# A change to a kernel

A Trainium2 kernel in raw Bass. Each change is traced through the code before it is run; then its result is given, and at the end why.

## The inputs

From the reference program:

~~~python
D_MODEL = 1024
BATCH = 1
SEQ = 1024
DEPTH = 1
CTX_LEN = 256
GRID_W = 64
EXPAND = 2
D_INNER = EXPAND * D_MODEL
D_FOURIER = D_INNER // 4
FOURIER_GROUP = 64
N_FOURIER_GROUPS = D_FOURIER // FOURIER_GROUP
D_SSD = D_INNER - D_FOURIER
SSD_HEAD_DIM = 64
N_SSD_HEADS = D_SSD // SSD_HEAD_DIM
N_BC_GROUPS = 4
HEADS_PER_GROUP = N_SSD_HEADS // N_BC_GROUPS
D_STATE = 128
CONV_K = 3
CONV_CH = D_SSD + 2 * N_BC_GROUPS * D_STATE
CHUNK = 128
D_PROJ = 2 * D_FOURIER + D_SSD + CONV_CH + 2 * N_SSD_HEADS
PROJ_SPLITS = (D_FOURIER, 2 * D_FOURIER, 2 * D_FOURIER + D_SSD, 2 * D_FOURIER + D_SSD + CONV_CH)
EPS = 1e-6
CHUNK_2 = 64
Q_BLOCK = 128
HEAD_DIM = 64
N_HEADS_FOX = 8
N_HEADS_DSA = 8
IDX_HEADS = 8
IDX_DIM = 64
TOPK_MAX = 256
ROPE_THETA = 10000.0
N_GROUPS = 4
EXPERTS_PER_GROUP = 8
N_EXPERTS = N_GROUPS * EXPERTS_PER_GROUP
TOP_K_INNER = 2
D_EXPERT = 512
W_FOX = N_HEADS_FOX * HEAD_DIM
W_DSA = N_HEADS_DSA * HEAD_DIM
_drawn_inputs = setup_inputs
def setup_inputs(seed=0):
    out = dict(first_inputs(seed))
    for name, value in second_inputs(seed + 1).items():
        if name != "x":
            out[name + "_2"] = value
    return out
def setup_inputs(seed=0):
    import zlib
    import numpy as np
    out = dict(_drawn_inputs(seed))
    spreads = {}
    factors = {'ctx': 8.0,
     'c_ctx': 8.0,
     'norm_w': 2.689,
     'conv_b': 5.427,
     'd_skip': 4.883,
     'ssd_norm_w': 3.558,
     'b_fourier': 8.0,
     'ada_b_2': 3.384,
     'norm1_g_2': 6.25,
     'norm2_g_2': 3.134,
     'b_gate_2': 8.0,
     'qn_fox_2': 8.0,
     'kn_fox_2': 8.0,
     'qn_dsa_2': 8.0,
     'kn_dsa_2': 8.0,
     'router_b_grp_2': 7.9,
     'router_b_exp_2': 8.0}
    for name, (base, spread) in spreads.items():
        noise = np.random.default_rng([zlib.crc32(name.encode()), seed]).standard_normal(out[name].shape)
        drawn = base * np.exp(spread * noise) if base else spread * noise
        out[name] = __import__('jax').numpy.asarray(drawn.astype(out[name].dtype))
    for name, factor in factors.items():
        out[name] = (out[name] * factor).astype(out[name].dtype)
    return out
~~~

## The kernel

This version passes the check below. Parts that the changes do not touch are left out, as marked.

~~~python
import numpy as np
import concourse.bass as bass
from concourse import mybir
from contextlib import ExitStack
F32, R32, I32 = mybir.dt.float32, mybir.dt.float32r, mybir.dt.int32
U32 = mybir.dt.uint32
ALU, ACT, AX = mybir.AluOpType, mybir.ActivationFunctionType, mybir.AxisListType
D, SEQ, CTX, P, KD = 1024, 1024, 256, 128, 8
NT, NC = SEQ // P, CTX // P
TOK = SEQ + CTX
DF, DS, NBC, NST = 512, 1536, 4, 128
NH, HP, HG = 24, 64, 6
# ... lines 13 to 16 left out
C_ID, C_LE, C_GE, C_GT, C_LT, C_ONE = range(6)
COLS2 = 4816
C_FQ, C_FK, C_FV, C_FL, C_DQ, C_DK, C_DV, C_IQ, C_IK, C_IW, C_GF = 0, 512, 1024, 1536, 1544, 2056, 2120, 2184, 2696, 2760, 2768
TOPK, NAH, HD = 256, 8, 64
DONE = -3e38
NE, NG, EG, DE = 32, 4, 8, 512
# ... lines 23 to 30 left out
        self.sem, self.unit, self.n = sem, unit, 0
    def up(self):
        self.n += 1
        return self.sem, self.unit
    def at(self, k):
        assert k > 0
        return self.sem, k * self.unit
    def now(self):
        return self.sem, self.n * self.unit
# ... lines 40 to 42 left out
        self.pe, self.dve, self.act, self.pool, self.sp = nc.tensor, nc.vector, nc.scalar, nc.gpsimd, nc.sync
        self.retired, self.clears = [], 0
        self.arrived, self.cleared = nc.alloc_semaphore("stage_left"), nc.alloc_semaphore("semaphores_cleared")
        self.bank = ctx.enter_context(nc.psum_tensor("banks", [P, 8, 512], F32))
# ... lines 47 to 56 left out
class Stage:
    def __init__(self, core, until=None):
        self.core, self.stack, self.signals = core, ExitStack(), []
        self.until = until or (core.pe, core.dve, core.act, core.pool, core.sp)
    def sb(self, name, shape, dt=F32, **where):
        return self.stack.enter_context(self.core.nc.sbuf_tensor(name, shape, dt, **where))
    def both(self, name, shape, **where):
# ... lines 64 to 66 left out
    def sem(self, name, unit=1):
        s = self.core.nc.alloc_semaphore(name)
        self.signals.append(Signal(s, unit))
        return self.signals[-1]
# ... lines 71 to 78 left out
        core = self.core
# ... lines 80 to 87 left out
def over(ap, axis, n):
    a = ap.unsqueeze(axis)
    shape = list(a.shape)
    shape[axis] = n
    return a.to_broadcast(shape)
# ... lines 93 to 98 left out
def products(pe, out, pairs, start=True, stop=True):
    for n, (a, b) in enumerate(pairs):
        last = pe.matmul(out, a, b, start=start and n == 0, stop=stop and n == len(pairs) - 1)
    return last
def three(ah, al, bh, bl):
    return [(ah, bh), (ah, bl), (al, bh)]
def turns(pe, pairs, ident):
    for o, a in pairs:
        last = pe.transpose(o, a, ident)
    return last
# ... lines 109 to 144 left out
        self.core, self.dram = core, dram
# ... lines 146 to 148 left out
        sp, g = self.core.sp, p - self.PIECES
# ... lines 150 to 159 left out
def front(core, dram, tables, cs, taps, ring, hh, hl, split_first):
    pe, dve, act, pool, sp = core.pe, core.dve, core.act, core.pool, core.sp
    mats, eps = tables["mats"], tables["eps"][:, 0:1]
    with Stage(core, (dve, act, pool, sp)) as s:
# ... lines 164 to 170 left out
        squared, rooted, inverted, normed, turned, copied = (s.sem("n_" + k) for k in ("squared", "rooted", "inverted", "normed", "turned", "copied"))
        summed, lined, cols_turned, flat_turned, cols_out, moded = (s.sem("n_" + k) for k in (
# ... lines 173 to 273 left out
        def lows(n):
            n0, m, _, k = parts[n]
# ... lines 276 to 295 left out
        self.core, self.ring = core, ring
        self.all = s.sb("w1", [P, 2, 2, KD, 256], R32)
        self.w = [[self.all[:, b, k] for k in range(2)] for b in range(2)]
        self.halves, self.parted, self.summed = s.sem("w1_high_done"), s.sem("w1_split"), s.sem("xbc_summed")
# ... lines 300 to 306 left out
def project_channels(core, dram, tables, taps, ring, splits, hh, hl, ready):
    pe, dve, act, pool, sp = core.pe, core.dve, core.act, core.pool, core.sp
    ident = tables["mats"][:, C_ID, :]
    w, parted, summed = splits.w, splits.parted, splits.summed
# ... lines 311 to 437 left out
def project_tokens(core, dram, tables, cs, ring, splits, hh, hl, banks_free):
    pe, dve, act, pool, sp = core.pe, core.dve, core.act, core.pool, core.sp
    win = dram["w_in"].rearrange("(k p) n -> p k n", p=P)
    with Stage(core) as s:
# ... lines 442 to 452 left out
        summed, gated, stored = s.sem("z_summed"), s.sem("z_silu_done"), [s.dma(f"z_stored{n}") for n in range(4)]
# ... lines 454 to 492 left out
        def fetch_mod(q):
            w_name, b_name, _, _, at = mods[q]
# ... lines 495 to 519 left out
        def close_mod(q):
            _, _, to, _, at = mods[q]
# ... lines 522 to 573 left out
class Transforms:
    def __init__(self, core, s, dram, tables, t, Xs, xds, H, HB):
        self.core, self.dram, self.tables, self.t, self.Xs, self.xds, self.H, self.HB = core, dram, tables, t, Xs, xds, H, HB
        half, n = SEQ // 2, NT + NC
        self.half = half
# ... lines 579 to 596 left out
        self.z_in, self.closed, self.biased, self.gated, self.stored = s.pair("f_z_in"), s.sem("f_closed"), s.sem("f_biased"), s.sem("f_gated"), s.pair("f_stored")
        self.bias, self.an = s.sb("s_bias", [P, 2 * NH]), s.sb("s_an", [P, 2 * NH])
        self.p, self.q, self.a = (s.sb("s_" + k, [P, n, 2 * NH]) for k in "pqa")
        self.rows_in, self.vec, self.sca, self.cum_summed = s.dma("s_rows_in"), s.sem("s_vec"), s.sem("s_sca"), s.sem("s_cum_summed")
# ... lines 601 to 608 left out
        sp, dram = self.core.sp, self.dram
# ... lines 610 to 619 left out
        sp, dram = self.core.sp, self.dram
# ... lines 621 to 624 left out
        dve, half, u, even = self.core.dve, self.half, self.u, self.even
# ... lines 626 to 631 left out
        pe, bank = self.core.pe, self.core.bank
# ... lines 633 to 638 left out
        act, dve, bank = self.core.act, self.core.dve, self.core.bank
# ... lines 640 to 642 left out
        pe, act, bank, half = self.core.pe, self.core.act, self.core.bank, self.half
# ... lines 644 to 649 left out
    def mix_tokens(self, j):
        pe, bank, half = self.core.pe, self.core.bank, self.half
# ... lines 652 to 658 left out
        for n in range(2):
            pairs = [(self.AC[:, k, 0, of], self.CS[:, 0, k, half * n:half + n]) for k in range(4)] + [(self.A_mid[:, of], self.edge[:, half * n:half + n])]
# ... lines 661 to 663 left out
        act, bank, b = self.core.act, self.core.bank, 1 + 2 * (j % 2)
# ... lines 665 to 671 left out
        dve, bank, half, A = self.core.dve, self.core.bank, self.half, self.A[j % 2]
# ... lines 673 to 681 left out
        sp = self.core.sp
# ... lines 683 to 687 left out
    def close(self, t):
        pe, bank = self.core.pe, self.core.bank
        if t == 0:
            pe.wait_ge(*self.w_in.at(2))
            pe.wait_ge(*self.out.at(8))
            pe.wait_ge(*self.edges_out.at(1))
        if t >= 4:
            pe.wait_ge(*self.biased.at(t - 3))
        products(pe, bank[:, 1 + t % 4, :], [(self.mT[:, k, P * t:P * t + P], self.wf[:, k, :]) for k in range(4)]).then_inc(*self.closed.up())
# ... lines 697 to 710 left out
        act, dve, vec, sca, p, q, n = self.core.act, self.core.dve, self.vec, self.sca, self.p, self.q, NT + NC
# ... lines 712 to 724 left out
        pe, act, dve, sp, vec, n, bank, mats, a = (self.core.pe, self.core.act, self.core.dve, self.core.sp, self.vec, NT + NC, self.core.bank,
                                                   self.tables["mats"], self.a)
# ... lines 727 to 747 left out
        act, dve, vec, sca, t, p, q, bank = self.core.act, self.core.dve, self.vec, self.sca, self.t, self.p, self.q, self.core.bank
        act.wait_ge(*self.cum_summed.at(1))
        dve.wait_ge(*self.cum_summed.at(1))
        for half in range(2):
# ... lines 752 to 768 left out
        sp, tile = self.core.sp, self.steps[k][0]
# ... lines 770 to 773 left out
        dve, (tile, way, _, _) = self.core.dve, self.steps[k]
# ... lines 775 to 832 left out
def state_space(core, dram, tables):
    pe, dve, act, pool, sp = core.pe, core.dve, core.act, core.pool, core.sp
    mats = tables["mats"]
    with Stage(core) as s:
# ... lines 837 to 857 left out
        rows_in, xb_in, X_in, z_in, stored = s.dma("s_norm_rows_in"), s.pair("s_xb_in"), s.pair("s_X_in"), s.dma("s_z_in"), s.pair("s_mix_stored")
        sums_in = s.pair("s_sums_in")
        cb_summed, cb_done = s.sem("cb_summed"), s.sem("cb_done")
        diffed, E_done, M_done, timed_done, off_summed, scaled, summed, gathered = (s.sem("s_" + k) for k in (
            "diffed", "E_done", "M_done", "timed", "y_off_summed", "y_off_scaled", "y_summed", "y_gathered"))
        skipped, weighed, stepping, stepped = (s.sem("s_" + k) for k in ("skipped", "weighed", "H_summed", "H_stepped"))
        vec, z_used, squared, rooted, gated = (s.sem("s_" + k) for k in ("gate_vec", "z_used", "squared", "rooted", "gated"))
        MASK = (mats[:, C_LE, :], mats[:, C_GE, :])
        N = NBC * NT
# ... lines 867 to 962 left out
        def both(n):
# ... lines 964 to 1062 left out
    def __init__(self, core, s, name, vec, rooted, sq=None):
        self.core, self.vec, self.rooted = core, vec, rooted
# ... lines 1065 to 1067 left out
        dve, act, vec, rooted = self.core.dve, self.core.act, self.vec, self.rooted
# ... lines 1069 to 1076 left out
def close_first(core, dram, tables, hh, hl, hl_raw, rows, spare, look_ahead, ahead, second):
    pe, dve, act, pool, sp = core.pe, core.dve, core.act, core.pool, core.sp
    ident = tables["mats"][:, C_ID, :]
    eps = tables["eps"][:, 0:1]
    with Stage(core) as s:
# ... lines 1082 to 1090 left out
        quarter, gated, added, vec, rooted = (s.sem("c_" + k) for k in ("quarter_summed", "gated", "added", "vec", "rooted"))
# ... lines 1092 to 1153 left out
        def close(t):
            y = h = acc[t]
            dve.wait_ge(*added.at(NT + t + 1))
            norm.rstd(y, eps)
            dve.scalar_tensor_tensor(out=x1[:], in0=y, scalar=norm.rs[:, 0:1], in1=fin, op0=ALU.mult, op1=ALU.mult).then_inc(*x1_done.up())
            sp.wait_ge(*x1_done.at(t + 1))
            sp.dma_start(dram["x1"][P * t:P * t + P, :], x1[:]).then_inc(*x1_stored.up())
            dve.wait_ge(*x1_done.at(t + 1))
            norm.rstd(x1[:], eps)
            dve.scalar_tensor_tensor(out=h, in0=x1[:], scalar=norm.rs[:, 0:1], in1=gain, op0=ALU.mult, op1=ALU.mult).then_inc(*vec.up())
            dve.wait_ge(*vec.now())
            dve.tensor_tensor(h, h, shift, ALU.add).then_inc(*h_done.up())
# ... lines 1166 to 1232 left out
def angles(core, s, dram, tables, vec, gains):
    dve, act, pool, sp = core.dve, core.act, core.pool, core.sp
    inv, posi, pos = s.sb("h_inv", [P, 32]), s.sb("h_posi", [P, NT], I32), s.sb("h_pos", [P, NT])
    cos, sin, ang, red, kk = (s.sb("h_" + k, [P, NT, 32]) for k in ("cos", "sin", "ang", "red", "kk"))
    rows_in, angles_done, scaled = s.dma("h_rows_in"), s.sem("h_angles_done"), s.sem("h_gains_done")
    sp.dma_start(inv[:], row(dram["rope_inv"])).then_inc(*rows_in.up())
    with core.nc.allow_non_contiguous_dma(reason="one position a partition"):
# ... lines 1240 to 1265 left out
        for to, table, half in zip(own, (cos, sin, cos, sin), (0, 1, 1, 0)):
# ... lines 1267 to 1271 left out
class Selection:
    def __init__(self, core, s, rows):
        self.core = core
        flat, at, self.score = flat2(rows[:]), 0, {}
# ... lines 1276 to 1318 left out
    def mark(self, g, k, tiles):
        dve, pool, done, j = self.core.dve, self.core.pool, self.done, self.groups[g][k]
        L, t, sc, need = P * (j + 1), self.bits[g][:, k:k + 1].bitcast(F32), self.score[j], self.need[g][:, k:k + 1]
        e, before = (a[:, 0:L] for a in tiles[2 * (k % 2):2 * (k % 2) + 2])
# ... lines 1323 to 1345 left out
        self.core, self.hh, self.hl, self.raw, self.raw_in = core, hh, hl, raw, raw_in
# ... lines 1347 to 1349 left out
        self.high_done, self.low_done, self.summed = s.sem("p_w_high_done"), s.sem("p_w_low_done"), s.sem("p_summed")
# ... lines 1351 to 1356 left out
        return sum(n for _, n in self.chunks[i][1])
# ... lines 1358 to 1360 left out
        sp, n = self.core.sp, 2 * i + half
# ... lines 1362 to 1364 left out
        for at, m in self.chunks[i][1]:
# ... lines 1366 to 1389 left out
        last = products(pe, self.core.bank[:, u % 4, 0:n], [p for k in ks for p in three(
            *(a[:, k, P * m:P * m + P] for a in (self.hh, self.hl)), *(a[:, k, 0:n] for a in self.w[i % 2]))], start=ks[0] == 0, stop=ks[-1] == KD - 1)
        if ks[-1] == KD - 1:
            last.then_inc(*self.summed.up())
def project_second(core, dram, tables, second, chosen, ahead):
    pe, dve, act, pool, sp = core.pe, core.dve, core.act, core.pool, core.sp
    ident, eps = tables["mats"][:, C_ID, :], tables["eps"][:, 0:1]
    with Stage(core) as s:
        o = [s.sb(f"p_o{b}", [P, 512]) for b in range(3)]
        chunks, units, width, summed, bank_read = second.chunks, second.units, second.width, second.summed, second.bank_read
# ... lines 1400 to 1402 left out
        kind = lambda u: chunks[units[u][0]][0]
# ... lines 1404 to 1419 left out
        def begin(u):
# ... lines 1421 to 1423 left out
            act.wait_ge(*summed.at(u + 1))
# ... lines 1425 to 1433 left out
            act.activation(o[b][:, 0:width(i)], src, ACT.Copy).then_inc(*evicted(act, u))
# ... lines 1435 to 1444 left out
            if k == "small":
                sp.dma_start(dram["proj"][at, C_DV:C_DV + HD], o[b][:, 72:136]).then_inc(*o_stored[b].up())
# ... lines 1447 to 1463 left out
        def normed(u):
            i, m = units[u]
            k, b = kind(u), u % 3
            if k in ("fq", "fk", "dq", "small"):
                nh = 1 if k == "small" else 8
                act.wait_ge(*vec.now())
                act.activation(sd[:, 0:nh], ss[:, 0:nh], ACT.Sqrt, bias=eps, scale=1.0 / 64).then_inc(*rooted.up())
                dve.wait_ge(*rooted.now())
                done(dve.reciprocal(rs[:, 0:nh], sd[:, 0:nh]))
                if k == "small":
                    done(dve.tensor_scalar(o[b][:, 8:72], o[b][:, 8:72], rs[:, 0:1], None, ALU.mult))
                else:
                    o_free(dve, u)
                    dve.tensor_tensor(h3(o[b][:]), h3(core.bank[:, u % 4, :]), over(rs[:], 2, 64), ALU.mult).then_inc(*evicted(dve, u))
            if k in ("dq", "iq", "small"):
                for e in (dve, pool):
                    e.wait_ge(*o_ready[u])
                    e.wait_ge(*vec.now())
                if k == "small":
                    rotate(o[b][:, 8:72], 1, m, factors["dgk"])
                    pool.wait_ge(*vec.now())
                    rotate(o[b][:, 136:200], 1, m, factors[None])
                else:
                    rotate(o[b][:], 8, m, factors["dgq" if k == "dq" else None])
                o_ready[u] = vec.now()
        def turn(u):
# ... lines 1490 to 1495 left out
            if k == "small":
                turns(pe, [(core.bank[0:64, 4 + z, 0:128], o[b][:, 8:72]), (core.bank[0:64, 4 + z, 128:256], o[b][:, 136:200])], ident).then_inc(*head_turned.up())
                src, (hi, lo) = core.bank[0:64, 4 + z, 0:256], (flat2(t)[0:64, 0:256] for t in part[z])
            else:
                turns(pe, [(core.bank[:, 4 + z, 128 * c:128 * c + 128], o[b][:, 128 * c:128 * c + 128]) for c in range(4)], ident).then_inc(*head_turned.up())
# ... lines 1501 to 1506 left out
            if gain:
                act.activation(hi, src, ACT.Copy, scale=gain[:, 0:1]).then_inc(*head_high.up())
                dve.wait_ge(*head_high.at(n + 1))
                dve.scalar_tensor_tensor(out=lo, in0=src, scalar=gain[:, 0:1], in1=hi.bitcast(F32), op0=ALU.mult, op1=ALU.subtract).then_inc(*head_low.up())
            else:
                act.activation(hi, src, ACT.Copy).then_inc(*head_high.up())
# ... lines 1513 to 1525 left out
        def gates():
# ... lines 1527 to 1546 left out
            pe.transpose(core.bank[0:64, 7, 0:128], flat(ft), ident).then_inc(*gates_summed.up())
            act.wait_ge(*gates_summed.at(2))
            act.activation(fx[0][:], core.bank[0:64, 7, 0:128], ACT.Copy).then_inc(*gates_high.up())
# ... lines 1550 to 1600 left out
        with Stage(core) as si:
            ikk, ikl = (si.sb(f"i_{k}", [2 * HD, SEQ], R32) for k in ("kk", "kl"))
            qt = [si.sb(f"i_q{b}", [2 * HD, NAH, P], R32) for b in range(2)]
# ... lines 1604 to 1606 left out
            scored, relu, vec = si.sem("i_scored"), si.sem("i_relu"), si.sem("i_vec")
# ... lines 1608 to 1613 left out
            def score(j0, h):
                for e in range(2):
                    j = j0 + e
                    L, wt, sc, n, banks = P * (j + 1), iw[:, j, h:h + 1], chosen.score[j], j - 2, flat2(core.bank[:, 4 + 2 * e:6 + 2 * e, :])
# ... lines 1618 to 1621 left out
                    for at in range(0, L, 512):
                        m = min(512, L - at)
                        last = products(pe, banks[:, at:at + m], [(qt[e][:, h, :], k[:, at:at + m]) for k in (ikk, ikl)])
                    last.then_inc(*scored.up())
                    if h == NAH - 1:
                        tile_used[n] = scored.now()
                        if n + 2 < NT - 2:
                            load_tile(n + 2)
                    act.wait_ge(*scored.now())
                    if r_free[e]:
                        act.wait_ge(*r_free[e])
                    act.activation(R[e][:, 0:L], banks[:, 0:L], ACT.Relu).then_inc(*relu.up())
                    bank_free[e] = relu.now()
                    dve.wait_ge(*relu.now())
                    if h == 0:
                        dve.tensor_scalar(sc, R[e][:, 0:L], wt, None, ALU.mult).then_inc(*vec.up())
                    else:
                        dve.wait_ge(*added[e])
                        dve.scalar_tensor_tensor(out=sc, in0=R[e][:, 0:L], scalar=wt, in1=sc, op0=ALU.mult, op1=ALU.add).then_inc(*vec.up())
                    added[e] = r_free[e] = vec.now()
                    if h == NAH - 1:
                        d = sc[:, L - P:L]
# ... lines 1644 to 1646 left out
            pool.memset(R[0][HD:2 * HD, :], 0.0).then_inc(*zeroed.up())
            dve.wait_ge(*zeroed.at(1))
            dve.tensor_scalar(ikl[HD:2 * HD, :], R[0][HD:2 * HD, :], 0.0, None, ALU.add).then_inc(*vec.up())
# ... lines 1650 to 1652 left out
            for rows in (slice(0, HD), slice(HD, 2 * HD)):
                pool.dma_start(ikk[rows, :], dram["ikT"][0]).then_inc(*keys_in.up())
            pool.dma_start(ikl[0:HD, :], dram["ikT"][1]).then_inc(*keys_in.up())
# ... lines 1656 to 1658 left out
            for u in range(GATES, len(units)):
# ... lines 1660 to 1671 left out
                if (i, m) == (len(chunks) - 1, 0):
                    for e in (dve, pool):
                        e.wait_ge(*summed.at(second.before(i)))
# ... lines 1675 to 1678 left out
def second_input(core, dram, tables, rows, chosen, ahead):
    with Stage(core) as s:
        hh = s.sb("p_high", [P, KD, SEQ], R32)
        hl_raw, hl = s.both("p_low", [P, KD, SEQ])
# ... lines 1683 to 1688 left out
        close_first(core, dram, tables, hh, hl, hl_raw, rows, raw, look_ahead, ahead, second)
        core.wait_for_cleared()
        project_second(core, dram, tables, second, chosen, ahead)
def attentions(core, dram, tables, ahead):
    with Stage(core) as s:
        rows = s.sb("c_rows", [P, 5, D])
        chosen = Selection(core, s, rows)
# ... lines 1696 to 1698 left out
        second_input(core, dram, tables, rows, chosen, ahead)
        ahead.make_more_room()
        attend(core, dram, tables, chosen, ahead)
class Ahead:
    def __init__(self, core, s, dram):
        self.core, self.s, self.dram = core, s, dram
# ... lines 1705 to 1708 left out
    def make_room(self):
        self.raw, self.low = self.s.both("m_w_low", [P, 2 * KD, D], side="right")
    def make_more_room(self):
        self.bias = self.s.sb("m_bg", [P, 2 * D], side="right")
        self.gates = self.s.sb("m_gs0", [P, 2 * D], side="right")
        self.o_raw, self.o_low = self.s.both("m_oT_low0", [P, KD, P], side="right")
# ... lines 1715 to 1727 left out
        half = self.low[:, KD * b:KD * b + KD, :].rearrange("p k n -> p (k n)")
        return [half[:, 2 * SEQ * n:2 * SEQ * n + 2 * SEQ].rearrange("p (e n) -> p e n", e=2) for n in range(4)]
    def empty_fox(self, b):
        dve, nothing = self.core.dve, self.core.zero[HD:2 * HD, :].unsqueeze(2).to_broadcast([HD, 2, SEQ])
        _, _, fkl, fq1 = self.fox_buffers(b)
        for to in (fkl, fq1):
            dve.tensor_scalar(to[HD:2 * HD, :, :], nothing, 0.0, None, ALU.add).then_inc(*self.fox_emptied.up())
        dve.wait_ge(*self.fox_emptied.now())
        dve.tensor_scalar(fq1[HD:HD + 2, :, :], nothing[0:2, :, :], 1.0, None, ALU.add).then_inc(*self.fox_emptied.up())
        self.emptied.append(self.fox_emptied.now())
    def load_fox(self, c):
        pool, dram, b, two = self.core.pool, self.dram, c % 2, slice(2 * c, 2 * c + 2)
        fkk, fq, fkl, fq1 = self.fox_buffers(b)
        for rows in (slice(0, HD), slice(HD, 2 * HD)):
            pool.dma_start(fkk[rows, :, :], dram["fkT"][two].rearrange("h d n -> d h n")).then_inc(*self.fox_in[b].up())
        pool.dma_start(fq, dram["fqT"][two].rearrange("h d n -> d h n")).then_inc(*self.fox_in[b].up())
        pool.dma_start(fkl[0:HD, :, :], dram["fkl"][two, 0:HD, :].rearrange("h d n -> d h n")).then_inc(*self.fox_in[b].up())
        pool.dma_start(fq1[0:HD, :, :], dram["fqT"][two, 0:HD, :].rearrange("h d n -> d h n")).then_inc(*self.fox_in[b].up())
        if c < 2:
            pool.wait_ge(*self.emptied[b])
        pool.dma_start(fkl[HD:HD + 2, :, :], dram["fkl"][two, HD:HD + 2, :].rearrange("h d n -> d h n")).then_inc(*self.fox_in[b].up())
    def load(self, j):
        of = self.dram[("w_proj_fox_2", "w_proj_dsa_2", "w_out_2", "w_out_2")[j // 2]].rearrange("(k p) n -> p k n", p=P)
        k = 2 * (j if j >= 4 else j % 2) - (8 if j >= 4 else 0)
        self.core.pool.dma_start(self.raw[:, 2 * j:2 * j + 2, :], of[:, k:k + 2, :]).then_inc(*self.w_in[j].up())
def attend(core, dram, tables, chosen, ahead):
    pe, dve, act, pool, sp = core.pe, core.dve, core.act, core.pool, core.sp
    ident = tables["mats"][:, C_ID, :]
    with Stage(core) as s:
# ... lines 1757 to 1772 stand in the diff
            ins.then_inc(*vec.up())
            dve.wait_ge(*vec.now())
        halves = [slice(HD * half, HD * half + HD) for half in range(2)]
        pv = dram["proj"].rearrange("(t p) n -> p t n", p=P)
        nothing = core.zero[HD:2 * HD, :].unsqueeze(2).to_broadcast([HD, 2, SEQ])
        dve.memset(far[:, :, 0:SEQ - P], 0.0).then_inc(*vec.up())
        dve.wait_ge(*chosen.masks_in.at(1))
        done(dve.tensor_copy(far[:, :, SEQ - P:SEQ], diagonals))
        tile_used = {}
        def load_tile(n):
            if n >= 2:
                pool.wait_ge(*tile_used[n - 2])
            pool.dma_start(qt[n % 2][:], dram["dqT"][:, :, P * n:P * n + P].rearrange("h d n -> d h n")).then_inc(*q_in[n % 2].up())
        bank_free = [None, None]
        logits = lambda e, L: flat2(core.bank[:, 2 * e:2 * e + 2, :])[:, 0:L]
        def dots(e, L, operands):
            if bank_free[e]:
                pe.wait_ge(*bank_free[e])
            for at in range(0, L, 512):
                m = min(512, L - at)
# ... lines 1793 to 1799 stand in the diff
            for e in range(2):
                if kind == "fox":
                    if j == NT - 1:
                        pe.wait_ge(*fox_in[b].at(6 * (c // 2 + 1)))
                        if c < 2:
                            pe.wait_ge(*ahead.emptied[b])
                    at = slice(P * j, P * j + P)
                    dots(e, L, [(fq[b][:, e, at], fkk[b][:, e, :]), (fq1[b][:, e, at], fkl[b][:, e, :])])
                else:
                    if c == 0:
# ... lines 1810 to 1813 left out
                    dots(e, L, [(qt[j % 2][:, h, :], dkk), (qt[j % 2][:, h, :], dkl)])
                score_ready[i, e] = scored.now()
            if kind == "fox" and j == 0:
                pool.wait_ge(*scored.now())
# ... lines 1818 to 1822 left out
            if kind == "dsa" and c == 3:
                tile_used[j] = scored.now()
                if j + 2 < NT:
                    load_tile(j + 2)
        def maxima(i):
            kind, j, c = pairs[i]
            L, b = P * (j + 1), i % 3
            if kind == "fox" or j < TOPK // P:
                mask = far[:, 0 if kind == "fox" else 1, SEQ - L:SEQ]
# ... lines 1832 to 1835 left out
            if i >= 3:
                dve.wait_ge(*turn_done[i - 3])
            for e in range(2):
                dve.wait_ge(*score_ready[i, e])
                dve.tensor_tensor_reduce(out=prob[b][:, e, 0:L], in0=logits(e, L), in1=mask, scale=-1.0, scalar=3.4e38, op0=ALU.add,
                                         op1=ALU.min, accum_out=nm[b][:, e:e + 1]).then_inc(*vec.up())
                max_done[i, e] = bank_free[e] = vec.now()
        def exponentials(i):
            _, j, _ = pairs[i]
            L, b = P * (j + 1), i % 3
            for e in range(2):
                act.wait_ge(*max_done[i, e])
                act.activation(prob[b][:, e, 0:L], prob[b][:, e, 0:L], ACT.Exp, bias=nm[b][:, e:e + 1], scale=-1.0,
                               accum_out=sm[b][:, e:e + 1]).then_inc(*exped.up())
            exp_done[i] = exped.now()
# ... lines 1851 to 1870 stand in the diff
                    pe.wait_ge(*turns_free[q % 2])
                turns(pe, [(core.bank[:, 4 + q % 2, 256 * (k % 2) + 128 * e:256 * (k % 2) + 128 * e + 128], prob[b][:, e, P * k:P * k + P])
                           for k in blocks for e in range(2)], ident).then_inc(*turned.up())
                act.wait_ge(*turned.now())
                if q == 0 and i >= 2:
                    act.wait_ge(*sum_done[i - 2])
                m = len(blocks)
# ... lines 1878 to 1908 stand in the diff
                ahead.load_outputs()
        sp.dma_start(fv[:], pv[:, :, C_FV:C_FV + 512]).then_inc(*values_in[0].up())
        def load_rest():
            ahead.empty_fox(1)
            dve.tensor_scalar(dkl[HD:2 * HD, :], nothing[:, 0, :], 0.0, None, ALU.add).then_inc(*vec.up())
            ahead.load_fox(1), load_tile(0), load_tile(1)
            for rows in halves:
# ... lines 1916 to 1940 stand in the diff
            chosen.fill(2 if pairs[i][0] == "fox" else 0 if pairs[i][1] < TOPK // P else 1, R)
def merge(core, dram, tables, look_ahead, ahead):
    pe, dve, act, pool, sp = core.pe, core.dve, core.act, core.pool, core.sp
    ident, eps = tables["mats"][:, C_ID, :], tables["eps"][:, 0:1]
    with Stage(core) as s:
        wph, woh = (s.sb(f"m_{k}_high", [P, KD, D], R32) for k in ("wp", "wo"))
        (wp_raw, wpl), (wo_raw, wol) = ((ahead.raw[:, at, :], ahead.low[:, at, :]) for at in (slice(0, KD), slice(KD, 2 * KD)))
        wr = s.sb("m_wr", [P, KD, NG + NE])
        gate, gain, shift = (s.sb("m_" + k, [P, D]) for k in ("gate", "gain", "shift"))
        bg = ahead.bias
        x, h = s.sb("m_x", [P, D]), s.sb("m_h", [P, D])
        oh, (o_raw, ol) = s.sb("m_oT_high", [P, KD, P], R32), zip((ahead.o_raw, ahead.o_low), s.both("m_oT_low1", [P, KD, P]))
# ... lines 1953 to 1957 left out
        vec, rooted, biased, gates_done = (s.sem("m_" + k) for k in ("vec", "rooted", "biased", "gates_done"))
# ... lines 1959 to 1961 left out
        projected, gated, merged, closed, scaled, x2_done, h_done, routed, logits_done = (s.sem(f"m_{k}") for k in (
            "projected", "gated", "merged", "closed", "scaled", "x2_done", "h_done", "routed", "logits_done"))
# ... lines 1964 to 1967 left out
        def split_weights(n):
            hi, lo, raw = (a[:, n % KD, :] for a in ((wph, wpl, wp_raw) if n < KD else (woh, wol, wo_raw)))
            act.wait_ge(*w_in[n // 2].at(1))
            act.activation(hi, raw, ACT.Copy).then_inc(*w_high.up())
# ... lines 1972 to 1983 left out
        def turn(q, src, turned):
            if bank_free:
                pe.wait_ge(*bank_free[-1])
            turns(pe, [(turn_bank(q)[:, P * j:P * j + P], src[:, 512 * q + P * j:512 * q + P * j + P]) for j in range(4)], ident).then_inc(*turned.up())
# ... lines 1988 to 1995 left out
        def split_o(t):
            b = t % 2
            act.wait_ge(*(o_in[b].at(2 * ((t + 1) // 2)) if t else ahead.o_in.at(2)))
            for j in range(2):
# ... lines 2000 to 2002 left out
                act.activation(hi, raw, ACT.Copy).then_inc(*o_high.up())
# ... lines 2004 to 2022 left out
        def project(t):
            b = t % 2
            for j in range(2):
# ... lines 2026 to 2030 left out
                for k in range(4 * j, 4 * j + 4):
                    if t == 0:
                        pe.wait_ge(*w_split.at(k + 1))
                    for half in range(2):
                        last = products(pe, core.bank[:, 2 * j + half, :], three(oh[:, k, :], ol[b][:, k, :], *(a[:, k, 512 * half:512 * half + 512] for a in (wph, wpl))),
# ... lines 2036 to 2043 left out
        def turn_merged(t):
            if t:
                act.wait_ge(*closed.at(t))
            pe.wait_ge(*merged.at(t + 1))
            for q in range(2):
                src = turn(q, gs[t % 2], m_turned)
                hi, lo = (a[:, 4 * q:4 * q + 4, :] for a in (mh, ml))
                act.activation(hi, src, ACT.Copy).then_inc(*m_high.up())
# ... lines 2052 to 2054 left out
        def close(t):
            if t:
                pe.wait_ge(*scaled.at(t))
            for k in range(KD):
                if k % 4 == 0:
                    pe.wait_ge(*m_low.at(2 * t + k // 4 + 1))
                if t == 0:
                    pe.wait_ge(*w_split.at(KD + k + 1))
                for half in range(2):
                    last = products(pe, core.bank[:, 4 + half, :], three(mh[:, k, :], ml[:, k, :], *(a[:, k, 512 * half:512 * half + 512] for a in (woh, wol))),
                                    start=k == 0, stop=k == KD - 1)
            last.then_inc(*closed.up())
        def finish(t):
# ... lines 2068 to 2070 left out
            dve.wait_ge(*closed.at(t + 1))
# ... lines 2072 to 2074 left out
            dve.tensor_tensor(h[:], flat(2), gate[:], ALU.mult).then_inc(*scaled.up())
            dve.wait_ge(*scaled.at(t + 1))
# ... lines 2077 to 2087 left out
        def turn_normed(t):
# ... lines 2089 to 2091 left out
            for q in range(2):
                src = turn(q, h, h_turned)
                act.activation(hT[:, 4 * q:4 * q + 4, :], src, ACT.Copy).then_inc(*h_copied.up())
            bank_free.append(h_copied.now())
        def router(t):
# ... lines 2097 to 2102 left out
            products(pe, core.bank[:, 0, 0:NG + NE], [(hT[:, k, :], wr[:, k, :]) for k in range(KD)]).then_inc(*routed.up())
# ... lines 2104 to 2137 left out
def route(core, dram, tables, rows, look_ahead, here, slot_there, weighed):
    pe, dve, act, pool, sp = core.pe, core.dve, core.act, core.pool, core.sp
    with Stage(core) as s:
        new = lambda name, *shape: s.sb("r_" + name, [P, *shape])
        vec, exped, counted = s.sem("r_vec"), s.sem("r_exped"), s.sem("r_counted")
# ... lines 2143 to 2176 left out
        act.activation(gl[:], gl[:], ACT.Exp).then_inc(*exped.up())
# ... lines 2178 to 2196 left out
        products(pe, runs, [(mats[:, C_ONE, :], w32[:, t, :]) for t in range(NT)]).then_inc(*counted.up())
        done(dve.tensor_tensor(t2[:], m[1][:], m[0][:], ALU.subtract))
        act.wait_ge(*vec.now())
        act.activation(t2[:], t2[:], ACT.Exp).then_inc(*exped.up())
        dve.wait_ge(*exped.at(1))
# ... lines 2202 to 2225 left out
        for j in range(2):
            some = slice(NT * j, NT * j + NT)
            done(dve.tensor_tensor(there[:, some, :], over(tile_numbers[:], 1, NT), over(tile_of[:, j, :], 2, SLOT_TILES), ALU.is_equal))
            dve.tensor_tensor(tokens_there[:, some, :], there[:, some, :], over(token_no[:], 2, SLOT_TILES), ALU.mult).then_inc(*placed.up())
            dve.tensor_tensor(here[:, some, :], over(spread[:], 1, NT), over(row_of[:, j, :], 2, P), ALU.is_equal).then_inc(*placed.up())
# ... lines 2231 to 2245 left out
        dve.wait_ge(*exped.at(2))
# ... lines 2247 to 2254 left out
        products(pe, core.bank[:, 7, 0:SLOT_TILES], [(here[:, n, :], slot_there[:, n, :]) for n in range(2 * NT)]).then_inc(*weighed.up())
class Weights:
    def __init__(self, core, s, dram):
        self.core, self.s, self.dram = core, s, dram
        self.order = [(0, 0), (0, 1)] + [piece for m in range(1, FIXED) for piece in ((m, 0), (m, 1), (m - 1, 2))] + [(FIXED - 1, 2)]
        self.order += [(m, j) for m in range(FIXED, SLOT_TILES) for j in range(3)]
        self.at = {piece: n for n, piece in enumerate(self.order)}
        self.raw, self.raw_in, self.high, self.low = [], [s.dma(f"e_raw_in{b}") for b in range(RAWS)], [], []
        self.high_done, self.low_done = s.sem("e_high_done"), s.sem("e_low_done")
        self.summed = [s.sem(f"e_w{k}_summed") for k in (1, 3, 2)]
# ... lines 2265 to 2273 left out
        sp, p = self.core.sp, self.at[m, j]
# ... lines 2275 to 2280 left out
    def split_high(self, m, j):
# ... lines 2282 to 2285 left out
        act.activation(self.high[p % HIGHS][:], self.raw[p % RAWS][:], ACT.Copy).then_inc(*self.high_done.up())
# ... lines 2287 to 2294 left out
def experts(core, dram, tables, weights, y, g, gate_row, weighed):
    pe, dve, act, pool, sp = core.pe, core.dve, core.act, core.pool, core.sp
    ident = tables["mats"][:, C_ID, :]
    with Stage(core) as s:
# ... lines 2299 to 2331 left out
        def up(m, j):
            pe.wait_ge(*weights.low_done.at(weights.at[m, j] + 1))
            pe.wait_ge(*x_low.at(2 * m + 2))
            if m:
                pe.wait_ge(*(acted, gated)[j].at(m))
            wh, wl = weights.parts(m, j)
            pairs = [pair for k in range(KD) for pair in three(xh[:, k, :], xl[:, k, :], wh[:, k, :], wl[:, k, :])]
            last = products(pe, core.bank[:, j, :], pairs)
            last.then_inc(*(first, third)[j].up())
# ... lines 2341 to 2362 left out
        def down(m):
# ... lines 2364 to 2369 left out
            for half in range(2):
                cols = slice(512 * half, 512 * half + 512)
                pairs = [pair for k in range(DE // P) for pair in three(gh[:, k, :], gl[:, k, :], wh[:, k, cols], wl[:, k, cols])]
# ... lines 2373 to 2511 left out
    pool, act, sp = core.pool, core.act, core.sp
# ... lines 2513 to 2535 left out
        dram[name] = nc.dram_tensor(name, shape, F32).ap()
    with ExitStack() as ctx:
        core = Core(nc, ctx)
# ... lines 2539 to 2547 left out
    arrays, dram = {}, {}
# ... lines 2549 to 2553 left out
        dram[name] = nc.dram_tensor("in_" + name, a.shape, mybir.dt.from_np(a.dtype), kind="ExternalInput").ap()
# ... lines 2555 to 2558 left out
~~~

## The check

Each version is built for the chip and then run in the instruction-level simulator with its race detector on. The run must end, and the outputs must be finite and agree with the reference within bounds. A version can fail by a data race, a semaphore race, a deadlock, NaN or inf, wrong values, a read of memory that it has not written, or a refusal by the build. The simulator fills memory that was never written with NaN and refuses most reads of bytes that still belong to an earlier tile.

## Change 1, to the kernel above

~~~diff
--- before.py
+++ after.py
@@ -1757,16 +1757,17 @@
         far, diagonals = ahead.bias[:].rearrange("p (m n) -> p m n", m=2), flat2(tables["dt"][:])[:, 0:2 * P].rearrange("p (m n) -> p m n", m=2)
         fkk, fq, fkl, fq1 = zip(ahead.fox_buffers(0), ahead.fox_buffers(1))
         dkk, dkl = (s.sb(f"a_{k}", [2 * HD, SEQ], R32) for k in ("dkk", "dkl"))
-        fv, dv = s.sb("a_fv", [P, NT, 512]), s.sb("a_dv", [P, NT, 2, HD])
+        fv, dv = s.sb("a_fv", [P, NT, 512]), s.sb("a_dv", [P, NT, HD])
         qt = [s.sb(f"a_q{b}", [2 * HD, NAH, P], R32) for b in range(2)]
         prob = [s.sb(f"a_P{b}", [P, 2, SEQ]) for b in range(3)]
         PT = [s.sb(f"a_PT{b}", [P, NT, 2, P]) for b in range(2)]
         R = [s.sb(f"a_R{b}", [P, SEQ]) for b in range(4)]
-        nm, sm, rc = ([s.sb(f"a_{k}{b}", [P, 2]) for b in range(3)] for k in ("nm", "sm", "rc"))
-        o = [s.sb(f"a_o{b}", [P, 2, P]) for b in range(2)]
+        nm, sm = ([s.sb(f"a_{k}{b}", [P, 2]) for b in range(3)] for k in ("nm", "sm"))
+        rc = [s.sb(f"a_rc{b}", [P, 2, HD]) for b in range(3)]
+        o, rows = ([s.sb(f"a_{k}{b}", [P, P]) for b in range(2)] for k in ("o", "inverse"))
         vec, values_in, keys_in = s.sem("a_vec"), s.pair("a_values_in"), s.dma("a_keys_in")
         fox_in, q_in = ahead.fox_in, s.pair("a_q_in")
-        scored, exped, scaled = (s.sem("a_" + k) for k in ("scored", "exped", "scaled"))
+        scored, exped, inverse_turned, inverse_copied = (s.sem("a_" + k) for k in ("scored", "exped", "inverse_turned", "inverse_copied"))
         turned, copied, summed, closed, stored = *(s.sem("a_" + k) for k in ("turned", "copied", "summed", "closed")), s.pair("a_stored")
         core.clear_retired()
         def done(ins):
@@ -1793,7 +1794,7 @@
                 last = products(pe, core.bank[:, 2 * e + at // 512, 0:m], [(q, k[:, at:at + m]) for q, k in operands])
             last.then_inc(*scored.up())
         pairs = [("fox", j, c) for c in range(4) for j in reversed(range(NT))] + [("dsa", j, c) for j in range(NT) for c in range(4)]
-        score_ready, exp_done, inverse_done, scale_done, turn_done, copy_done, sum_done, out_free, max_done = ({} for _ in range(9))
+        score_ready, exp_done, inverse_done, turn_done, copy_done, sum_done, out_free, max_done = ({} for _ in range(8))
         def scores(i):
             kind, j, c = pairs[i]
             L, b = P * (j + 1), c % 2
@@ -1851,20 +1852,15 @@
         def inverses(i):
             b = i % 3
             dve.wait_ge(*exp_done[i])
-            dve.reciprocal(rc[b][:], sm[b][:]).then_inc(*vec.up())
+            if i >= 3:
+                dve.wait_ge(*inverse_turned.at(i - 2))
+            dve.reciprocal(rc[b][:], over(sm[b][:], 2, HD)).then_inc(*vec.up())
             inverse_done[i] = vec.now()
-        def normed(i):
-            _, j, _ = pairs[i]
-            L, b = P * (j + 1), i % 3
-            pool.wait_ge(*inverse_done[i])
-            both = prob[b][:, :, 0:L]
-            pool.tensor_tensor(both, both, over(rc[b][:], 2, L), ALU.mult).then_inc(*scaled.up())
-            scale_done[i] = scaled.now()
         turns_free = [None, None]
         def turn_probs(i):
             _, j, _ = pairs[i]
             b = i % 3
-            pe.wait_ge(*scale_done[i])
+            pe.wait_ge(*exp_done[i])
             for q in range(j // 2 + 1):
                 blocks = range(2 * q, min(2 * q + 2, j + 1))
                 if turns_free[q % 2]:
@@ -1878,31 +1874,44 @@
                 act.activation(PT[i % 2][:, 2 * q:2 * q + m, :, :].rearrange("p k e n -> p (k e n)"), core.bank[:, 4 + q % 2, 0:256 * m], ACT.Copy).then_inc(*copied.up())
                 turns_free[q % 2] = copied.now()
             turn_done[i], copy_done[i] = turned.now(), copied.now()
+            q = j // 2 + 1
+            if turns_free[q % 2]:
+                pe.wait_ge(*turns_free[q % 2])
+            pe.wait_ge(*inverse_done[i])
+            turns(pe, [(core.bank[:, 4 + q % 2, 0:P], rc[b][:].rearrange("p e d -> p (e d)"))], ident).then_inc(*inverse_turned.up())
+            act.wait_ge(*inverse_turned.now())
+            if i >= 2:
+                act.wait_ge(*out_free[i - 2])
+            act.activation(rows[i % 2][:], core.bank[:, 4 + q % 2, 0:P], ACT.Copy).then_inc(*inverse_copied.up())
+            turns_free[q % 2] = inverse_copied.now()
         def weigh_values(i):
             kind, j, c = pairs[i]
             z = i % 2
-            out = core.bank[:, 6 + z, 0:256]
             pe.wait_ge(*copy_done[i])
             if i == 0:
                 pe.wait_ge(*values_in[0].at(1))
             if pairs[i] == ("dsa", 0, 0):
-                pe.wait_ge(*values_in[1].at(2))
+                pe.wait_ge(*values_in[1].at(1))
             if i >= 2:
                 pe.wait_ge(*out_free[i - 2])
-            products(pe, out, [(fv[:, k, P * c:P * c + P] if kind == "fox" else dv[:, k, :, :].rearrange("p a d -> p (a d)"),
-                                PT[z][:, k, :, :].rearrange("p e n -> p (e n)")) for k in range(j + 1)]).then_inc(*summed.up())
+            for k in range(j + 1):
+                for e in range(2):
+                    at = P * c + HD * e
+                    last = pe.matmul(core.bank[HD * e:HD * e + HD, 6 + z, 0:P], fv[:, k, at:at + HD] if kind == "fox" else dv[:, k, :], PT[z][:, k, e, :],
+                                     start=k == 0, stop=k == j)
+            last.then_inc(*summed.up())
             sum_done[i] = summed.now()
         def close(i):
             kind, j, c = pairs[i]
             z, at = i % 2, slice(P * j, P * j + P)
-            act.wait_ge(*sum_done[i])
+            dve.wait_ge(*sum_done[i])
+            dve.wait_ge(*inverse_copied.at(i + 1))
             if i >= 2:
-                act.wait_ge(*stored[z].at(2 * (i // 2)))
-            act.activation(o[z][:].rearrange("p e n -> p (e n)"), core.bank[:, 6 + z, 0:256], ACT.Copy).then_inc(*closed.up())
+                dve.wait_ge(*stored[z].at(i // 2))
+            dve.tensor_tensor(o[z][:], core.bank[:, 6 + z, 0:P], rows[z][:], ALU.mult).then_inc(*closed.up())
             out_free[i] = closed.now()
             sp.wait_ge(*closed.now())
-            for e in range(2):
-                sp.dma_start(dram[f"o{kind}T"][P * c + HD * e:P * c + HD * e + HD, at], o[z][HD * e:HD * e + HD, e, :]).then_inc(*stored[z].up())
+            sp.dma_start(dram[f"o{kind}T"][P * c:P * c + P, at], o[z][:]).then_inc(*stored[z].up())
             if pairs[i] == ("dsa", TOPK // P - 1, 3):
                 sp.wait_ge(*max_done[i, 1])
                 ahead.load_bias()
@@ -1916,25 +1925,24 @@
                 pool.dma_start(dkk[rows, :], dram["dkT"][0]).then_inc(*keys_in.up())
             pool.dma_start(dkl[0:HD, :], dram["dkT"][1]).then_inc(*keys_in.up())
             return vec.now()
-        for half in range(2):
-            sp.dma_start(dv[:, :, half, :], pv[:, :, C_DV:C_DV + HD]).then_inc(*values_in[1].up())
+        sp.dma_start(dv[:], pv[:, :, C_DV:C_DV + HD]).then_inc(*values_in[1].up())
         ahead.load_gates()
         N = len(pairs)
-        for p in range(-2, N + 1):
+        for p in range(-2, N + 2):
             if p == 1:
                 all_emptied = load_rest()
             if p + 2 < N:
                 scores(p + 2)
+            if 0 <= p - 2:
+                close(p - 2)
             if 0 <= p < N:
                 turn_probs(p)
-            if 0 <= p - 1:
+            if 0 <= p - 1 < N:
                 weigh_values(p - 1)
             if 0 <= p + 1 < N:
-                inverses(p + 1), normed(p + 1)
+                inverses(p + 1)
             if p + 2 < N:
                 maxima(p + 2), exponentials(p + 2)
-            if 0 <= p - 1:
-                close(p - 1)
             if p + 2 == N:
                 ahead.add_bias()
             i = min(p + 2, N - 1)
~~~

### Trace

1. The diff in order.
   - Allocation: `dv` loses its doubled axis, `rc` becomes [P,2,HD] ×3, `o` becomes [P,P] ×2, and `rows` is a new [P,P] ×2. Semaphore `scaled` goes; `inverse_turned` and `inverse_copied` come.
   - Dictionaries: `scale_done` goes, leaving eight.
   - `inverses`: reciprocal of a broadcast `sm`, with a wait on `inverse_turned`. `normed` on Pool goes.
   - `turn_probs`: waits on `exp_done`; a transpose of `rc` into bank 4+q%2 and an ACT copy into `rows` are added.
   - `weigh_values`: two matmul groups per tile, on partitions 0–63 and 64–127 of bank 6+z.
   - `close`: moves from ACT to DVE, multiplies, and does one store instead of two.
   - Driver: one `dv` load, `close(p - 2)` placed before `turn_probs(p)`, and the loop runs to N+1.

2. Space per partition: `dv` goes from 4096 to 2048 bytes, `rc` from 24 to 1536, `o` from 2048 to 1024, and `rows` adds 1024. The net is 536 bytes less. `rows` inside `load_rest` is a local loop name of that function, so the new list in `attend` is not rebound.

3. Who fills `dv`? `sp.dma_start(dv[:], pv[:, :, C_DV:C_DV + HD])` has shape [128,8,64] on both sides and is the only `values_in[1]` increment shown. The PE waits `values_in[1].at(1)` at ("dsa",0,0), i=32. Counts agree. Both heads read the one copy `dv[:, k, :]`, as the former duplicate gave the same values.

4. `inverses(i)`: `over(sm[b][:], 2, HD)` is [128,2] → [128,2,64], matching `rc[b]`. It waits `exp_done[i]`, so both accumulator outputs have landed. Can `rc[b]` be overwritten while the PE reads it? For i=3, `inverse_turned.at(1)` is the transpose of pair 0; for i=63, at(61) is that of pair 60. The slot is the same modulo 3.
   Can ACT refill `sm[b]` too early? `exponentials(i+3)` waits `max_done[i+3]`, a `vec` value from a DVE instruction issued at p=i+1, after `inverses(i)` at p=i-1. The Trainium skill on PSUM says the VectorE queue is strict FIFO, and both increments are attached to their instructions; the later count includes the earlier one.

5. Removing `normed` takes a Pool write of `prob` and its wait away. PE now reads `prob[b]` after `pe.wait_ge(*exp_done[i])`, whose value is the last `exped` of that pair, covering both heads. The next writer is `maxima(i+3)`, with `dve.wait_ge(*turn_done[i - 3])` counted at its own i; that is `turned.now()` after all probability blocks. Of the other Pool work printed, the reloads carry their own waits: `load_tile` on `tile_used`, the fox reload on `scored.now()`. Lines 1818–1822, 1832–1835 and `chosen.fill` are unseen.

6. The new transpose: `rc[b]` as [128,128], rows queries, columns 64e+d. The output in bank 4+q%2 has partition 64e+d and column query, so `rows[64e+d, query] = 1/sum[query,e]`.
   Bank use: with j=7, q=0..3 use banks 4,5,4,5, then q=4 uses bank 4 after `turns_free[0]`, the copy of q=2. With j=0, block q=0 uses bank 4 and q=1 uses bank 5. After the copy, `turns_free[q % 2] = inverse_copied.now()` guards the next pair's use. PE and ACT thus never hold one bank together, which the skill's PSUM page reports as a collision if they do.
   Is `turn_done` or `copy_done` upset? Both were taken before the extra transpose from separate semaphores, so their meaning stays.

7. `rows[i % 2]` is rewritten by ACT after `out_free[i - 2]`. Is that key set? In iteration p, `close(p - 2)` precedes `turn_probs(p)`, so `out_free[p-2]` exists; for i=2 it is `out_free[0]`. Its closing instruction is the DVE multiply that read `rows`.

8. Values: stationary `fv[:, k, at:at + HD]` is [128,64] with at=128c+64e, moving `PT[z][:, k, e, :]` is [128,128], output [64,128] at start partition 0 or 64. Do the interleaved groups erase one another? The two `start=k == 0` matmuls clear bank 6+z over quadrants 0–1 and 2–3 respectively. The Trainium skill on PSUM says groups in different quadrants of one bank are independent and that `first_mm` clears only the quadrants written. At k=1, e=0 therefore adds. The start partitions 0 and 64 are allowed column positions, the PE program order makes one increment on the last matmul sufficient, and the operands are all fp32.
   Result row 64e+d, column query is the weighted value of head 2c+e, matching the old kept blocks.

9. `close(i)`: one PSUM input and one SBUF input on VectorE, fp32 output to SBUF; legal. It waits `sum_done[i]` and `inverse_copied.at(i+1)`, one increment per pair: i=0 at(1), i=63 at(64). The product divides by the sum, after the value product instead of before; linear in the probabilities, with exponentials at most 1.
   Stores: one per pair per parity. i=2 waits stored[0].at(1), i=39 waits stored[1].at(19), which covers 1,3,…,37; i=63 waits stored[1].at(31). One store per semaphore is in flight. A single DMA writes rows P*c..P*c+127, as the two did.

10. `ahead.load_outputs()` is reached at i=39, ("dsa",1,3). Does it read unfinished stores? The DVE closes 38 and 39 waited on stores through 36 and 37, and `sp.wait_ge(*closed.now())` passes that to SP. Token tile 0 of dsa is pairs 32–35, and fox tile 0's last is pair 31; both are covered. `load_bias` still waits `max_done[39,1]`.

11. Deadlock, run at p=20. PE: scores 22 need maxima 21 (issued at p=19); turn 20 needs exponentials 20 (p=18) and inverses 20 (p=19); weigh 19 needs copies from p=19 and `out_free[17]`, closed at p=19. DVE: close 18 needs sums from p=19 and the copy from p=18; inverses 21 need exponentials 21 (p=19) and the transpose of pair 18; maxima 22 need turn 19 and scores 22. ACT: turn 20 needs PE, sums 18, and close 18, which waits nothing from ACT later than p=18. No edge points forward.
   First trips: at p=-1 `inverses(0)` follows `exponentials(0)` of p=-2. At p=0, close is skipped and turn 0 finds `inverse_done[0]`. End: p=64 weighs pair 63 and closes 62; p=65 closes 63, with weigh barred by `< N`. The extra fill call uses i=63, already the clamp's value; its body is unseen.

12. Nothing printed leaves a reader ahead of its writer. The riskiest new access is ACT's overwrite of `rows` while DVE may read it, closed by `act.wait_ge(*out_free[i - 2])`; next are the two groups sharing bank 6+z, closed by separate quadrants. The remaining doubt is unseen lines using a removed name. The forecast is a pass.

Verdict before the run: it passes the check (chance of passing: 87 in 100).

### Result

The version passed the check. It also gave the right result on a Trainium2 chip.

## Why change 1 passed

A near version failed with a data race:

~~~text
PsumBankConflict: PSUM bank conflict (core 0): Activation READ(banks) and the earlier PE WRITE(banks) both use PSUM bank 6, partitions 0-31, and nothing orders them: the earlier instruction is PE instruction #6707 and engine Activation is only synchronized with PE instructions through #6698.
Prior Instruction I-15767 :  PE Matmult out=[dt.float32@banks_set+3072:[[4096, 64], [1, 128]]] in=[dt.float32@a_PT0_set+1024:[[2048, 128], [1, 128]], dt.float32@a_fv_set+2048:[[4096, 128], [1, 64]]] start_tensor_calc=False stop_tensor_calc=False tile_size=(128, 64) tile_position=(0, 0) 
[cut]
~~~

From that version to this one:

~~~diff
--- before.py
+++ after.py
@@ -1875,4 +1875,14 @@
                 turns_free[q % 2] = copied.now()
             turn_done[i], copy_done[i] = turned.now(), copied.now()
+            q = j // 2 + 1
+            if turns_free[q % 2]:
+                pe.wait_ge(*turns_free[q % 2])
+            pe.wait_ge(*inverse_done[i])
+            turns(pe, [(core.bank[:, 4 + q % 2, 0:P], rc[b][:].rearrange("p e d -> p (e d)"))], ident).then_inc(*inverse_turned.up())
+            act.wait_ge(*inverse_turned.now())
+            if i >= 2:
+                act.wait_ge(*out_free[i - 2])
+            act.activation(rows[i % 2][:], core.bank[:, 4 + q % 2, 0:P], ACT.Copy).then_inc(*inverse_copied.up())
+            turns_free[q % 2] = inverse_copied.now()
         def weigh_values(i):
             kind, j, c = pairs[i]
@@ -1885,8 +1895,4 @@
             if i >= 2:
                 pe.wait_ge(*out_free[i - 2])
-            pe.wait_ge(*inverse_done[i])
-            pe.transpose(core.bank[:, 6 + z, P:2 * P], rc[i % 3][:].rearrange("p e d -> p (e d)"), ident).then_inc(*inverse_turned.up())
-            act.wait_ge(*inverse_turned.now())
-            act.activation(rows[z][:], core.bank[:, 6 + z, P:2 * P], ACT.Copy).then_inc(*inverse_copied.up())
             for k in range(j + 1):
                 for e in range(2):
@@ -1928,10 +1934,10 @@
             if p + 2 < N:
                 scores(p + 2)
+            if 0 <= p - 2:
+                close(p - 2)
             if 0 <= p < N:
                 turn_probs(p)
             if 0 <= p - 1 < N:
                 weigh_values(p - 1)
-            if 0 <= p - 2:
-                close(p - 2)
             if 0 <= p + 1 < N:
                 inverses(p + 1)
~~~

The easiest break is the new trip of the inverse row through PSUM: PE transposes `rc`, ACT copies the result, and PE goes on with other matmuls.

The near version put the transpose in `core.bank[:, 6 + z, P:2 * P]`, let ACT copy it, and issued the value matmuls into columns `0:P` of the same bank with no PE wait on that copy. The message reports an Activation read against PE #6707 in bank 6, partitions 0-31, with Activation ordered only through #6698. The printed operands (`a_PT0_set+1024`, `a_fv_set+2048`, output 64 wide at tile position (0, 0)) are the value matmul with k=4, e=0. Eight matmuls for k=0 to 3 and this one make nine, so #6698 is likely the transpose. The Activation side is cut, but the `rows` copy is the only ACT read of bank 6 printed in that version's `attend`, so it is likely the reader.

The deciding rule, from the PSUM page and the message, is bank by quadrant: disjoint columns do not help.

This version uses bank `4 + q % 2`. PE waits `turns_free[q % 2]` before writing there, and `turns_free[q % 2] = inverse_copied.now()` makes the next use of that bank wait for the copy. In the printed lines of `attend`, bank 6+z is then written only by the value matmuls and read only by DVE in `close`, behind `sum_done` and `out_free`.

The trace in hindsight. The forecast was right. Step 6 decided it: it ran banks 4 and 5 for j=7 and j=0 and found the guard on both sides of the copy. Step 12 ranked the `rows` overwrite highest, whereas the near run shows the bank to be the riskier place.

Step 11 is false in "waits nothing from ACT later than p=18". `close(18)` waits for the sums of pair 18, which PE issues at p=19 behind `turn_probs(19)`. There j=4, and q=2 waits for ACT's copy of q=0, made at p=19. That is still before turn 20, so no cycle follows.

Step 10 rested on the unprinted body of `load_outputs`. Steps 5 and 11 left `chosen.fill` and a few lines unseen. The pass settles, for the simulator, the doubt over removed names; the chip run gave right results.

To carry over. When an extra transpose and its evacuation are placed in a PSUM bank that later matmuls write, check that PE waits for the evacuating copy before its next write to that bank and quadrant, even where the columns are disjoint.
